# A change to a kernel

A Trainium2 kernel in raw Bass. Each change is traced through the code before it is run; then its result is given, and at the end why.

## The inputs

From the reference program:

~~~python
D_MODEL = 1024
BATCH = 1
SEQ = 4096
DEPTH = 1
CHUNK = 64
PLE_DIM = 256
GLA_HEADS = 4
GLA_DK = 64
GLA_DV = 128
GLA_WIDTH = GLA_HEADS * GLA_DV
GLA_QK = GLA_HEADS * GLA_DK
GATE_RANK = 16
GATE_TAU = 16.0
CONV_WIDTH = 512
CONV_K = 3
D_MIX = GLA_WIDTH + CONV_WIDTH
SPLITS = [GLA_QK, GLA_QK, GLA_WIDTH, GLA_WIDTH, GATE_RANK,
          CONV_WIDTH, CONV_WIDTH, CONV_WIDTH, CONV_WIDTH]
D_IN = int(sum(SPLITS))
EPS = 1e-6
kernel_name = "hybrid_gla_shortconv_block"
_drawn_inputs = setup_inputs
def setup_inputs(seed: int = 0) -> dict:
    key = jax.random.key(seed)
    ks = jax.random.split(key, 16)
    f32 = jnp.float32
    x = jax.random.normal(ks[0], (BATCH, SEQ, D_MODEL), f32)
    p = jax.random.normal(ks[1], (DEPTH, BATCH, SEQ, PLE_DIM), f32)
    norm_w = 1.0 + 0.02 * jax.random.normal(ks[2], (DEPTH, D_MODEL), f32)
    w_in = jax.random.normal(ks[3], (DEPTH, D_MODEL, D_IN), f32) * D_MODEL ** -0.5
    w_alpha_up = jax.random.normal(ks[4], (DEPTH, GATE_RANK, GLA_QK), f32) * GATE_RANK ** -0.5
    b_alpha = 0.5 + 0.1 * jax.random.normal(ks[5], (DEPTH, GLA_QK), f32)
    gla_norm_w = 1.0 + 0.02 * jax.random.normal(ks[6], (DEPTH, GLA_DV), f32)
    conv_w = jax.random.normal(ks[7], (DEPTH, CONV_K, CONV_WIDTH), f32) * CONV_K ** -0.5
    conv_b = 0.02 * jax.random.normal(ks[8], (DEPTH, CONV_WIDTH), f32)
    w_out = jax.random.normal(ks[9], (DEPTH, D_MIX, D_MODEL), f32) * D_MIX ** -0.5
    w_ple = jax.random.normal(ks[10], (DEPTH, PLE_DIM, D_MODEL), f32) * PLE_DIM ** -0.5
    w_ple_gate = jax.random.normal(ks[11], (DEPTH, D_MODEL, D_MODEL), f32) * D_MODEL ** -0.5
    b_ple_gate = 0.02 * jax.random.normal(ks[12], (DEPTH, D_MODEL), f32)
    final_norm_w = 1.0 + 0.02 * jax.random.normal(ks[13], (D_MODEL,), f32)
    return {"x": x, "p": p, "norm_w": norm_w, "w_in": w_in, "w_alpha_up": w_alpha_up,
            "b_alpha": b_alpha, "gla_norm_w": gla_norm_w, "conv_w": conv_w, "conv_b": conv_b,
            "w_out": w_out, "w_ple": w_ple, "w_ple_gate": w_ple_gate, "b_ple_gate": b_ple_gate,
            "final_norm_w": final_norm_w}
def setup_inputs(seed=0):
    import zlib
    import numpy as np
    out = dict(_drawn_inputs(seed))
    spreads = {}
    factors = {'norm_w': 2.899,
     'b_alpha': 3.218,
     'gla_norm_w': 178.832,
     'conv_b': 67.267,
     'b_ple_gate': 200.0,
     'final_norm_w': 20.592,
     'w_ple_gate': 30.256,
     'p': 7.363,
     'w_ple': 7.373}
    for name, (base, spread) in spreads.items():
        noise = np.random.default_rng([zlib.crc32(name.encode()), seed]).standard_normal(out[name].shape)
        drawn = base * np.exp(spread * noise) if base else spread * noise
        out[name] = __import__('jax').numpy.asarray(drawn.astype(out[name].dtype))
    for name, factor in factors.items():
        out[name] = (out[name] * factor).astype(out[name].dtype)
    return out
~~~

## The kernel

This version passes the check below. Parts that the changes do not touch are left out, as marked.

~~~python
from contextlib import ExitStack
import concourse.bass as bass
from concourse import mybir
P = 128
D_MODEL, SEQ = 1024, 4096
TB = 512
NB = SEQ // TB
KT = D_MODEL // P
HEADS, DK, DV = 4, 64, 128
QK, RANK, CHUNK = HEADS * DK, 16, 64
KA = QK + RANK
TT = TB // P
NCH = TB // CHUNK
PLE_K = 2
UP = 96
# ... lines 16 to 18 left out
HALF_A, HALF_B = slice(0, TB // 2), slice(TB // 2, TB)
BIG = D_MODEL * 4
ROW = TB * 4
# ... lines 22 to 26 left out
LOG_EXP = "natural_log_exp_and_others"
V_NORM, V_GLA, V_CW, V_CB, V_BG, V_FIN = 0, 8, 9, 21, 25, 33
N_VEC = 41
# ... lines 30 to 32 left out
P1, P6, P7, P2, P5, P3, P4 = range(7)
NP = NB // 2
STEPS = 3 * NP
CONV_STEPS = 2 * NP
Q11, Q12, Q21, Q22 = range(4)
OPERAND = (Q11, Q11, Q12, Q21, Q11, Q22, Q21)
A_BANK = (2, 0, 1, 5)
C_BANK = (6, 3, 4, 7)
CC, CU, GC, CB = range(4)
HT = TB // 2
# ... lines 43 to 48 stand in the diff
MAIN = (0, 1, 2)
O_BANK = (3, 4)
DS_BANK = (5, 6)
SMALL = 7
STAT = 5
H_SCALED, H_DONE = 1, 2
TILES = {GLA: 14}
# ... lines 56 to 62 stand in the diff
          out, y_scratch, h_scratch, n_scratch, w_scratch, g_scratch):
    with ExitStack() as ctx:
        def sb(name, shape, dt=F32):
            return ctx.enter_context(nc.sbuf_tensor(name, shape, dt))
        def sem(name):
# ... lines 68 to 70 left out
        ps = [ctx.enter_context(nc.psum_tensor(f"bank{i}", [P, 512], F32)) for i in range(8)]
# ... lines 72 to 74 left out
        XH = sb("XH", [P, KT, TB], F32R)
        xl_at = (nc.sbuf_base + 31) // 32 * 32
        XL = sb("XL", [P, KT, TB], F32R)
        XHg = over("XHg", [P, 2, 4, HT], xh_at, F32R)
        XLg = over("XLg", [P, 2, 4, HT], xl_at, F32R)
        WPH = over("WPH", [P, PLE_K, KT, P], xh_at + 4 * ROW, F32R)
        WPL = over("WPL", [P, PLE_K, KT, P], xl_at + 4 * ROW, F32R)
        at = (nc.sbuf_base + 31) // 32 * 32
        sb("region", [P, 78080 // 4])
        vec = sb("vec", [P, N_VEC])
        eps = sb("eps", [P, 1])
        mask_at = (nc.sbuf_base + 31) // 32 * 32
        mask = sb("mask", [P, P + 2])
        ones = sb("ones", [P, P], F32R)
# ... lines 89 to 91 left out
        WC = over("WC", [P, 7, 4, 2, 4, P], w_at, F32R)
        VH = over("VH", [P, 4, KT, P], w_at, F32R)
        VL = over("VL", [P, 4, KT, P], w_at + 4 * BIG, F32R)
        KAH = over("KAH", [P, KT, KA], w_at + 8 * BIG, F32R)
        KAL = over("KAL", [P, KT, KA], w_at + 8 * BIG + KT * KA * 4, F32R)
        qg_at = w_at + 8 * BIG + 2 * KT * KA * 4
        QG = over("QG", [P, 6, 2, KT, P], qg_at, F32R)
        L = over("L", [P, TT, QK], qg_at + 12 * BIG)
        v_sb = over("v_sb", [P, TT, HEADS * DV], qg_at + 13 * BIG)
        bias = over("bias", [P, QK], qg_at + 15 * BIG)
# ... lines 102 to 106 left out
        raws = (raw, raw_odd)
# ... lines 108 to 156 left out
        acc = over("acc", [P, 2, TB], at + 29 * ROW)
        total = over("total", [P, TB], at + 31 * ROW)
        total_lo = over("total_lo", [P, TB], at + 31 * ROW, F32R)
        total_hi = over("total_hi", [P, TB], at + 32 * ROW, F32R)
        R_out = over("R_out", [P, TB], at + 33 * ROW)
        p_raw = over("p_raw", [P, PLE_K, TB], at + 34 * ROW)
        PL = over("PL", [P, PLE_K, TB], at + 34 * ROW, F32R)
# ... lines 164 to 179 left out
        first_sq, first_sum, first_mean, first_root = (sem(f"first_{i}") for i in ("sq", "sum", "mean", "root"))
# ... lines 181 to 226 left out
        prep_stored = [sem(f"prep_stored{i}") for i in range(6)]
# ... lines 228 to 247 left out
        rows_stored = [sem(f"rows_stored{i}") for i in range(8)]
# ... lines 249 to 252 left out
        gx_lo = sem("gx_lo")
        g_prod = sem("g_prod")
        g_copied = sem("g_copied")
        g_sum = sem("g_sum")
# ... lines 257 to 260 left out
        g_sq = sem("g_sq")
        g_acc = sem("g_acc")
        g_t1, g_t2, g_t3, g_t4 = (sem(f"g_t{i}") for i in (1, 2, 3, 4))
        out_sum = sem("out_sum")
        out_sum_hi = sem("out_sum_hi")
        out_split = sem("out_split")
        out_mean = sem("out_mean")
        out_root = sem("out_root")
        out_rstd = sem("out_rstd")
        out_norm = sem("out_norm")
# ... lines 271 to 323 left out
        h_count = 16 * NB * KT // 8
# ... lines 325 to 340 left out
        def square_place(b, u):
            if u in FIRST_SQUARE:
                return acc[:, RESULT[u // 2][0]]
            return osq[:, ADDED.index(u) % 2]
        def wait_prepared(eng, phases):
            for i in range(6):
                if phases < 4:
                    eng.wait_ge(prep_stored[i], 16 * 4 * phases * PREP_STORES[i])
                else:
                    eng.wait_ge(prep_stored[i], 16 * 4 * (3 * PREP_STORES[i] + LATE_STORES[i]))
        block = ctx.enter_context(nc.Block())
        @block.sync
        def _(sp):
# ... lines 354 to 359 left out
            def store_heads(b):
                for h in range(HEADS):
                    sp.wait_ge(head_step, 2 * (4 * b + h) + H_DONE)
                    tokens = slice(h % 2 * TB // 2, (h % 2 + 1) * TB // 2)
                    sp.dma_start(y_scratch[b, :, h // 2 * 2:h // 2 * 2 + 2, tokens],
# ... lines 365 to 374 left out
            def load_weights(ph, i):
                sp.dma_start(WC[:, i].bitcast(F32), w_scratch[ph, i].rearrange("p (q h k c) -> p q h k c", q=4, h=2, k=4)
                             ).then_inc(w_chunk[i], 16)
            def first_weights():
# ... lines 379 to 384 left out
                load_weights(0, P2)
                wait_tile(sp, GLA, NB - 1, 11)
                load_weights(0, P5)
                wait_tile(sp, GLA, NB - 1, 13)
                load_weights(0, P3)
                sp.wait_ge(ds_done, NCH * NB)
                sp.wait_ge(gm_done, NB)
                load_weights(0, P4)
            def next_weights(g, i):
                if g % NP < NP - 1:
# ... lines 395 to 403 stand in the diff
                sp.dma_start(y_scratch[2 * (g % NP) + t, :, 4 + 2 * (g // NP) + jj], y_sb[:, n % 2]).then_inc(
                    y_stored[n % 2], 16)
            def conv(g):
                if g > 0:
                    store_y(g - 1, 2, 1, 0)
# ... lines 409 to 412 left out
                next_weights(g, P2)
                store_y(g, 0, 0, 0)
                next_weights(g, P5)
                next_weights(g, P3)
                store_y(g, 1, 0, 1)
                next_weights(g, P4)
# ... lines 419 to 425 left out
            def store_h(n):
                b, m = tile_of(n)
                sp.wait_ge(c_out, c_count(CONV_STEPS) + n + 1)
                sp.dma_start(h_scratch[b, :, m], xt[:, n % 8]).then_inc(rows_stored[n % 8], 16)
                if n + 6 < 16 * NP:
                    if n >= 2:
                        sp.wait_ge(rows_stored[(n + 6) % 8], 16 * ((n + 6) // 8))
                    load_xt(n + 6)
            def out_proj(g):
# ... lines 435 to 440 left out
                if g == STEPS - 1:
# ... lines 442 to 449 left out
                if g == STEPS - 1:
                    sp.wait_ge(sx_lo, 2 * (7 * g + P5 + 1))
                    for c in range(8):
                        sp.wait_ge(rows_stored[c], 16 * 2 * (NP - 1))
# ... lines 454 to 467 left out
            def store_out(b, odd):
                for c in range(4):
                    sp.wait_ge(out_norm, 8 * b + 2 * c + 2)
                    sp.dma_start(out[b, :, 2 * c:2 * c + 2], raws[odd][:, 2 * c:2 * c + 2]).then_inc(
                        rows_stored[c], 16)
            def gate(b):
                if b == 0:
                    for c in range(8):
                        sp.wait_ge(rows_stored[c], h_count)
                else:
                    store_out(b - 1, (b - 1) % 2)
                if b < NB - 1:
                    if b > 0:
                        for c in range(4):
                            sp.wait_ge(rows_stored[c], h_count + 16 * b)
                    load_raw(raws[(b + 1) % 2], h_scratch[b + 1], NB + b + 1)
# ... lines 484 to 494 left out
            sp.dma_start(vec[:], vectors).then_inc(consts_loaded, 16)
            sp.dma_start(mask[:], masks[:, 0:P + 2]).then_inc(consts_loaded, 16)
            sp.dma_start(ident[:], masks[:, P + 2:]).then_inc(consts_loaded, 16)
            sp.dma_start(bias[:], b_alpha).then_inc(consts_loaded, 16)
# ... lines 499 to 507 left out
            first_weights()
            store_heads(NB - 1)
            for g in range(CONV_STEPS):
                conv(g)
            for g in range(CONV_STEPS, STEPS):
# ... lines 513 to 521 stand in the diff
            pool.memset(eps[:], EPS).then_inc(memsets, 1)
            pool.memset(hist[:, NCH - 1], 0.0).then_inc(memsets, 1)
            for pair in range(2):
                pool.memset(q_diag[pair][:], 0.0).then_inc(memsets, 1)
            pool.memset(wup_raw[:], 0.0).then_inc(memsets, 1)
# ... lines 527 to 537 left out
            for n in range(N_W):
# ... lines 539 to 556 left out
                elif n < W_Q:
                    hi, lo = VH[:, n - W_V], VL[:, n - W_V]
                    src = source_tile.rearrange("p (k c) -> p k c", k=KT)
# ... lines 560 to 566 left out
                else:
                    pool.tensor_scalar(hi, src, 1.0, 0.0, ALU.mult, ALU.add).then_inc(w_hi, 1)
# ... lines 569 to 576 left out
            def split(n, ph, q, made, i, j, hi_before):
                buf, hi = buffers_of(ph)
                if hi_before > 0:
                    pool.wait_ge(prep_stored[5], 16 * hi_before)
                pool.tensor_scalar(hi[:], buf[:, j], 1.0, 0.0, ALU.mult, ALU.add).then_inc(prep_done, 1)
                pool.wait_ge(prep_done, 18 * n + made + 1)
                part = slice(2 * q * TB, 2 * q * TB + TB)
                pool.dma_start(w_scratch[ph, i, :, part], hi[:].bitcast(F32)).then_inc(prep_stored[5], 16)
# ... lines 585 to 587 left out
                pool.dma_start(w_scratch[ph, i, :, part], buf[:, j]).then_inc(prep_stored[j], 16)
            def prep_load(ph, q):
# ... lines 590 to 592 left out
                if n > 0:
                    pool.wait_ge(prep_stored[0], 16 * n)
                    pool.wait_ge(prep_stored[1], 16 * n)
                    pool.wait_ge(prep_stored[2], 16 * 2 * n)
                    pool.wait_ge(prep_stored[3], 16 * 2 * n)
# ... lines 598 to 601 left out
            def prep_part(ph, q, i):
                n = 4 * ph + q
                if i == 0:
                    pool.wait_ge(prep_loaded[0], 16 * (n + 1))
                    pool.wait_ge(prep_loaded[1], 16 * (n + 1))
                    if n > 0:
                        pool.wait_ge(prep_stored[4], 16 * n)
# ... lines 609 to 613 left out
                elif i == 2:
                    pool.wait_ge(prep_stored[2], 16 * (2 * n + 1))
# ... lines 616 to 619 left out
                elif i == 4:
                    pool.wait_ge(prep_stored[3], 16 * (2 * n + 1))
# ... lines 622 to 627 left out
            def late_load(q):
# ... lines 629 to 633 left out
                else:
                    pool.wait_ge(prep_stored[2], 16 * (24 + 2 * q))
                    pool.wait_ge(prep_stored[3], 16 * (24 + q))
                pool.dma_start(PB_late[:, 0:2], first.rearrange("p (h c) -> p h c", h=2)).then_inc(prep_loaded[0], 16)
                pool.dma_start(PB_late[:, 2:4], second.rearrange("p (h c) -> p h c", h=2)).then_inc(prep_loaded[1], 16)
            def late_part(q, i):
                made = 12 * q
                if i == 0:
                    pool.wait_ge(prep_loaded[0], 16 * (12 + q + 1))
                    pool.wait_ge(prep_loaded[1], 16 * (12 + q + 1))
                    if q > 0:
                        pool.wait_ge(prep_stored[4], 16 * (12 + q))
# ... lines 646 to 648 left out
                elif i == 1:
                    pool.wait_ge(prep_stored[2], 16 * (24 + 2 * q + 1))
# ... lines 651 to 664 left out
            def piece(n, src, raw_buf, hi_buf, hi_dst, lo_dst):
# ... lines 666 to 669 left out
                pool.tensor_scalar(hi_buf, raw_buf, 1.0, 0.0, ALU.mult, ALU.add).then_inc(tile_split, 1)
# ... lines 671 to 684 left out
            def prep_tile(m):
                if m == 0:
                    wait_prepared(pool, 4)
                columns = slice(m * D_MODEL, (m + 1) * D_MODEL)
# ... lines 689 to 700 left out
            def load_quadrant(g, quadrant):
                half, t = quadrant // 2, quadrant % 2
                b = 2 * (g % NP) + t
# ... lines 704 to 709 left out
            def difference(g, a, b, made):
                for h in range(2):
                    k = slice(2 * h, 2 * h + 2)
# ... lines 713 to 720 left out
            load_quadrant(0, Q21)
            for g in range(STEPS):
                s = 7 * g
                pool.wait_ge(rq_loaded[Q12], 16 * (g + 1))
# ... lines 725 to 735 stand in the diff
                pool.wait_ge(t4_made, 2 * (g + 1))
                difference(g, Q11, Q11, t1_made)
                if g == STEPS - 1:
                    continue
                if g == CONV_STEPS - 1:
                    for c in range(2):
                        pool.wait_ge(y_stored[c], y_count(NP + 1))
# ... lines 743 to 747 left out
                split_waits(s + P5)
                load_quadrant(g + 1, Q11)
                if g in GATE_SLOTS:
                    gate_parts(g, 1)
                split_waits(s + P3)
                pool.wait_ge(t1_made, 2 * (g + 1))
                load_quadrant(g + 1, Q22)
                if g in GATE_SLOTS:
                    gate_parts(g, 2)
                split_waits(s + P4)
                load_quadrant(g + 1, Q21)
        @block.tensor
        def _(pe):
            def big_tile(phase, b, i, acc_ap, products, after=None, waits=None):
# ... lines 762 to 765 left out
                for k in range(KT):
# ... lines 767 to 781 left out
                    mm = nc.tensor.matmul(acc_ap, hl[0], hl[1], start=False, stop=(k == KT - 1))
                    if last:
                        mm.then_inc(x_free, 1)
                    elif k == KT - 1:
                        mm.then_inc(tile_done[phase], 1)
# ... lines 787 to 818 left out
            def v_tile(b, t, after=None):
# ... lines 820 to 823 left out
                bank = main_bank(b, v_place(b, t))[:, :].rearrange("p (s c) -> p s c", s=4)
# ... lines 825 to 830 left out
            def pair_out(b, pair, c):
# ... lines 832 to 836 left out
                bank = ps[O_BANK[half]][:].rearrange("p (h c t) -> p h c t", h=2, c=NCH // 2)
                mm = nc.tensor.matmul(bank[:, :, c % (NCH // 2)], hist[:, c, pair], q_diag[pair][:, c],
                                      start=True, stop=True)
                if c % (NCH // 2) == NCH // 2 - 1:
                    mm.then_inc(o_done, 1)
# ... lines 842 to 855 left out
            def turn_a(b):
# ... lines 857 to 861 left out
                for t in range(TT):
                    mm = nc.tensor.transpose(ps[SMALL][0:UP, t * P:t * P + P], a_rep[:, t], ident[:])
                mm.then_inc(aT_done, 1)
            def logits(b, i):
                for t in range(2 * i, 2 * i + 2):
                    mm = nc.tensor.matmul(ps[SMALL][:, (t % 2) * QK:(t % 2) * QK + QK],
                                          aT[:, t * P:t * P + P], wup[:], start=True, stop=True)
                mm.then_inc(z_done, 1)
# ... lines 870 to 873 left out
            def chunk_sums(b):
                for f in range(2):
                    for t in range(TT):
                        mm = nc.tensor.matmul(ps[SMALL][:, f * NCH + 2 * t:f * NCH + 2 * t + 2],
                                              L[:, t, f * P:f * P + P], member, start=True, stop=True)
                mm.then_inc(gm_done, 1)
            def increments(b, group):
                for h in range(HEADS):
                    for ch in range(GROUP * group, GROUP * group + GROUP):
                        rows = slice(CHUNK * (ch % 2), CHUNK * (ch % 2) + CHUNK)
                        mm = nc.tensor.matmul(
# ... lines 885 to 887 left out
                        if h == HEADS - 1:
                            mm.then_inc(ds_done, 1)
# ... lines 890 to 967 left out
            def stage_of(g, i, hook):
                s = 7 * g + i
                for q in range(4):
                    if g % NP == 0 and q == 0:
                        pe.wait_ge(w_chunk[i], 16 * (g // NP + 1))
                    bank = ps[(A_BANK if i in (P1, P6, P7, P4) else C_BANK)[q]]
                    wait_bank(g, i, q)
                    for k in range(4):
                        if q == 0 and k % 2 == 0:
                            pe.wait_ge(sx_hi, 2 * s + k // 2 + 1)
                        xh, xl = XH[:, slot(s) + k], XL[:, slot(s) + k]
                        nc.tensor.matmul(bank[:], WC[:, i, q, 0, k], xh, start=(k == 0 and i in (P1, P2, P5)),
                                         stop=False, skip_group_check=True)
                        nc.tensor.matmul(bank[:], WC[:, i, q, 1, k], xh, start=False, stop=False,
                                         skip_group_check=True)
                        if q == 0 and k % 2 == 0:
                            pe.wait_ge(sx_lo, 2 * s + k // 2 + 1)
                        mm = nc.tensor.matmul(bank[:], WC[:, i, q, 0, k], xl, start=False, stop=(k == 3),
                                              skip_group_check=True)
                        if q == 3:
                            mm.then_inc(sx_free, 1)
                        elif k == 3:
                            mm.then_inc(product_done, 1)
                        if hook is not None:
                            hook(16 * i + 4 * q + k)
            def wait_bank(g, i, q):
# ... lines 994 to 1016 left out
                elif i == P2:
                    pe.wait_ge(c_out, c12(g - 1, q))
                elif i == P5:
                    pe.wait_ge(c_out, c11(g, q))
                elif i == P3:
# ... lines 1022 to 1038 left out
            def wait_out_read(bank):
                if bank in A_BANK:
                    pe.wait_ge(c_out, c21(STEPS - 1, A_BANK.index(bank)))
                else:
                    pe.wait_ge(c_out, c12(STEPS - 1, C_BANK.index(bank)))
            def gate_product(b, i):
                z = 7 * b + i
                banks = GATE_A if i in (P1, P6, P7, P4) else GATE_C
                for q in range(4):
                    if b == 0 and q == 0:
                        pe.wait_ge(w_chunk[i], 16 * 4)
                    if q % 2 == 0:
                        wait_gate_bank(b, i, q // 2)
                    if q == 0:
# ... lines 1053 to 1067 stand in the diff
                    wait_out_read((GATE_A if i == P1 else GATE_C)[pair])
                elif i == P1:
                    pe.wait_ge(g_sig, 8 * (b - 1) + 7 + pair)
                elif i == P2:
                    pe.wait_ge(g_sum, 6 * (b - 1) + 5 + pair)
# ... lines 1073 to 1076 left out
                elif i == P5:
                    pe.wait_ge(g_sum, 6 * b + 1 + pair)
                elif i == P3:
                    pe.wait_ge(g_sum, 6 * b + 3 + pair)
                else:
                    pe.wait_ge(g_copied, 6 * b + 5 + pair)
            def ple_unit(b, u):
                n = 8 * b + u
                if n == 0:
                    pe.wait_ge(wp_loaded, 32)
                if u == 0:
                    pe.wait_ge(p_hi, b + 1)
                    pe.wait_ge(p_lo, b + 1)
                if n < 3:
                    wait_out_read(PLE_BANK[n])
                else:
                    pe.wait_ge(g_scaled, n - 2)
                t, half = RESULT[u // 2]
                tokens = slice(t * HT, t * HT + HT)
                for j in range(2):
                    m = 4 * half + 2 * (u % 2) + j
                    acc_ap = ps[PLE_BANK[n % 3]][:, j * HT:j * HT + HT]
                    for k in range(PLE_K):
                        nc.tensor.matmul(acc_ap, WPH[:, k, m], PH[:, k, tokens], start=(k == 0), stop=False)
                        nc.tensor.matmul(acc_ap, WPL[:, k, m], PH[:, k, tokens], start=False, stop=False)
                        mm = nc.tensor.matmul(acc_ap, WPH[:, k, m], PL[:, k, tokens], start=False,
                                              stop=(k == PLE_K - 1))
                mm.then_inc(ple_done, 1)
            def gate(b):
                gate_product(b, P1)
                gate_product(b, P6)
# ... lines 1108 to 1127 stand in the diff
            first_mean_of(HALF_A).then_inc(first_mean, 1)
            pe.wait_ge(suffix_ready, 1)
            over_blocks(pe, gla, apart=2)
            for g in range(STEPS):
# ... lines 1132 to 1138 stand in the diff
                for k in range(KT):
                    act.wait_ge(n_ready, 8 * step + k + 1)
                    if not (isinstance(step, int) and step == 0):
                        act.wait_ge(x_free, 8 * (step - 1) + k + 1)
                    nc.scalar.activation(XH[:, k], src[:, k], ACT.Copy).then_inc(x_hi, 1)
# ... lines 1144 to 1154 left out
            def x_rms(s):
                act.wait_ge(x_mean, s + 1)
                nc.scalar.activation(R[:], ps[SMALL][:], ACT.Ln, bias=eps[:], scale=1.0 / D_MODEL).then_inc(
                    x_root, 1)
                act.wait_ge(x_root, s + 1)
                nc.scalar.activation(R[:], R[:], ACT.Exp, scale=-0.5).then_inc(x_rstd, 1)
# ... lines 1161 to 1165 left out
            def first_rms(half, mean, root, rstd):
                act.wait_ge(mean, 1)
                nc.scalar.activation(R[:, half], ps[SMALL][:, half], ACT.Ln, bias=eps[:], scale=1.0 / D_MODEL
                                     ).then_inc(root, 1)
                act.wait_ge(root, 1)
                nc.scalar.activation(R[:, half], R[:, half], ACT.Exp, scale=-0.5).then_inc(rstd, 1)
            def evacuate(b, i, dst, src, func=ACT.Copy, scale=1.0):
                wait_tile(act, GLA, b, i)
                nc.scalar.activation(dst, src, func, scale=scale).then_inc(evacuated, 1)
            def ka_out(b, t):
# ... lines 1176 to 1179 left out
                bank = ps[MAIN[ka_place(b, t) % 3]]
# ... lines 1181 to 1188 left out
            def q_out(b, t):
# ... lines 1190 to 1192 left out
                for odd in range(2):
                    rows = slice(DK * odd, DK * odd + DK)
                    mm = nc.scalar.activation(
                        q_diag[t][rows, :, odd], ps[MAIN[(8 + t) % 3]][rows, :].rearrange("p (c t) -> p c t", c=NCH),
                        ACT.Copy, scale=DK ** -0.5)
                mm.then_inc(evacuated, 1)
# ... lines 1199 to 1208 left out
            def head_rms(b, h):
# ... lines 1210 to 1212 left out
                nc.scalar.activation(rt[:], ps[SMALL][:], ACT.Ln, bias=eps[:], scale=1.0 / DV).then_inc(
                    head_root, 1)
                act.wait_ge(head_root, 4 * b + h + 1)
                nc.scalar.activation(rt[:], rt[:], ACT.Exp, scale=-0.5).then_inc(head_rstd, 1)
# ... lines 1217 to 1221 left out
            def log_sigmoid(b):
                act.wait_ge(z_neg, b + 1)
                nc.scalar.activation(tmp[:], tmp[:], ACT.Exp).then_inc(z_exp, 1)
            def log_sigmoid_ln(b):
                act.wait_ge(z_exp, b + 1)
                nc.scalar.activation(tmp[:], tmp[:], ACT.Ln, bias=1.0).then_inc(z_log, 1)
            def decay_out(b, i):
                act.wait_ge(cum_done, 2 * b + i + 1)
                nc.scalar.activation(tmp[:, i], ps[SMALL][:], ACT.Exp).then_inc(decay, 1)
            def gamma_out(b):
# ... lines 1232 to 1234 left out
                nc.scalar.activation(gamma[:].rearrange("p f c -> p (f c)"), ps[SMALL][:, 0:2 * NCH],
                                     ACT.Exp).then_inc(gamma_ready, 1)
# ... lines 1237 to 1332 left out
            def last_low(g):
                wait_product(act, 7 * g + P4, CC)
                act.wait_ge(u_made, 3 * (g + 1))
                nc.scalar.activation(ccs[:], ps[A_BANK[CC]][:], ACT.Copy).then_inc(low_out, 1)
                wait_product(act, 7 * g + P4, GC)
# ... lines 1338 to 1390 left out
            def gate_hi(z):
# ... lines 1392 to 1405 left out
                if z < 2:
                    act.wait_ge(sx_free, 4 * (7 * STEPS - 1))
                else:
                    act.wait_ge(g_prod, 4 * (z - 1))
                nc.scalar.activation(XHg[:, z % 2], gate_operand(z), ACT.Copy).then_inc(gx_hi, 1)
            def gate_copy(b, i, pair):
                act.wait_ge(g_prod, 4 * (7 * b + i) + 2 * pair + 2)
                if i == P7:
                    act.wait_ge(g_sum, 6 * b + 1 + pair)
                elif b == 0:
                    act.wait_ge(xt_e, 12 * NP)
                elif i == P1:
                    act.wait_ge(g_sum, 6 * (b - 1) + 3 + pair)
                else:
                    act.wait_ge(g_sum, 6 * (b - 1) + 5 + pair)
                nc.scalar.activation((EBg if i == P6 else EAg)[:, pair], ps[GATE_A[pair]][:], ACT.Copy).then_inc(
                    g_copied, 1)
            def sigmoid(b, u):
                n = 8 * b + u
                tile = gt[:, n % 3]
                if u < 6:
                    act.wait_ge(g_sum, 6 * b + u + 1)
                    src = tile
                else:
                    act.wait_ge(g_prod, 4 * (7 * b + P4) + 2 * (u - 6) + 2)
                    act.wait_ge(g_mixed, n - 2)
                    src = ps[GATE_A[u - 6]][:]
                half = RESULT[u // 2][1]
                for j in range(2):
                    m = 4 * half + 2 * (u % 2) + j
                    mm = nc.scalar.activation(two(tile)[:, j], two(src)[:, j], ACT.Sigmoid,
                                              bias=vec[:, V_BG + m:V_BG + m + 1])
                mm.then_inc(g_sig, 1)
            def gate_square(b, u):
                act.wait_ge(g_mixed, 8 * b + u + 1)
                if u in FIRST_SQUARE:
                    if b > 0:
                        act.wait_ge(out_sum, b)
                else:
                    n = 6 * b + ADDED.index(u)
                    if n >= 2:
                        act.wait_ge(g_acc, n - 1)
                nc.scalar.activation(two(square_place(b, u)), unit_view(raws[b % 2], u), ACT.Square).then_inc(g_sq, 1)
            def gate(b):
# ... lines 1450 to 1456 left out
                gate_hi(z + P2)
                split_p_hi(b)
                if b > 0:
                    nc.scalar.preload_act_table_set(LOG_EXP)
                    out_rms(b - 1)
                gate_hi(z + P5)
                sigmoid(b, 0)
                gate_copy(b, P7, 0)
                sigmoid(b, 1)
                gate_copy(b, P7, 1)
                gate_hi(z + P3)
                gate_square(b, 0)
                gate_square(b, 1)
                sigmoid(b, 2)
                sigmoid(b, 3)
                gate_hi(z + P4)
                gate_square(b, 2)
# ... lines 1474 to 1488 stand in the diff
                    out_root, 1)
                act.wait_ge(out_root, b + 1)
                nc.scalar.activation(R_out[:], R_out[:], ACT.Exp, scale=-0.5).then_inc(out_rstd, 1)
            def value_hi(tiles):
                for i in tiles:
                    act.wait_ge(early_loaded[2 + i], 16)
                    nc.scalar.activation(VH[:, i], early_v[i].rearrange("p (k c) -> p k c", k=KT), ACT.Copy).then_inc(
                        v_hi, 1)
            act.wait_ge(memsets, 5)
            nc.scalar.preload_act_table_set(LOG_EXP)
            first_square(HALF_A, first_loaded, range(KT), first_sq)
# ... lines 1500 to 1507 left out
            for k in range(KT):
# ... lines 1509 to 1513 left out
            for k in range(KT):
# ... lines 1515 to 1517 left out
            act.wait_ge(up_loaded, 48)
            nc.scalar.activation(wup[:], wup_raw[:], ACT.Copy).then_inc(up_hi, 1)
            over_blocks(act, gla, apart=2)
            for g in range(STEPS):
# ... lines 1522 to 1528 stand in the diff
                for k in ks:
                    dve.wait_ge(x_hi, 8 * step + k + 1)
                    nc.vector.tensor_tensor(XL[:, k], src[:, k], XH[:, k].bitcast(F32), ALU.subtract).then_inc(
                        x_lo, 1)
# ... lines 1533 to 1542 left out
            def normalise(step, ks):
                for k in ks:
                    if k % 2 == 0:
                        dve.wait_ge(raw_loaded[k // 2], 16 * (step + 1))
                    nc.vector.scalar_tensor_tensor(out=raw[:, k], in0=raw[:, k],
                                                   scalar=vec[:, V_NORM + k:V_NORM + k + 1], in1=R[:],
                                                   op0=ALU.mult, op1=ALU.mult).then_inc(n_ready, 1)
# ... lines 1550 to 1553 left out
            def head(b, h):
                n = 4 * b + h
                pair, half = h // 2, h % 2
                tokens = slice(half * TB // 2, (half + 1) * TB // 2)
# ... lines 1558 to 1561 left out
                nc.vector.scalar_tensor_tensor(out=y_sb[:, h % 2], in0=ps[O_BANK[h % 2]][:],
                                               scalar=vec[:, V_GLA:V_GLA + 1], in1=rt[:],
                                               op0=ALU.mult, op1=ALU.mult).then_inc(head_step, 1)
                dve.wait_ge(head_step, 2 * n + H_SCALED)
                dve.wait_ge(evacuated, 14 * b + 12 + 2 * pair)
                nc.vector.tensor_tensor(flat, flat, sg[:, 2 * pair:2 * pair + 2, tokens], ALU.mult).then_inc(
# ... lines 1568 to 1573 left out
            def add_bias(b, i):
# ... lines 1575 to 1577 left out
                nc.vector.tensor_tensor(L[:, 2 * i:2 * i + 2], ps[SMALL][:].rearrange("p (t c) -> p t c", t=2),
                                        bias[:].unsqueeze(1).broadcast_to([P, 2, QK]), ALU.add).then_inc(z_ready, 1)
            def minus_abs(b):
# ... lines 1581 to 1584 left out
                nc.vector.scalar_tensor_tensor(out=tmp[:].rearrange("p i c -> p (i c)"), in0=z, scalar=-1.0,
                                               in1=z, op0=ALU.mult, op1=ALU.min).then_inc(z_neg, 1)
# ... lines 1587 to 1601 left out
            def decay_k(b, i):
                dve.wait_ge(decay, 2 * b + i + 1)
                k = ka_sb[:, 2 * i:2 * i + 2, 0:QK]
                nc.vector.tensor_tensor(k, k, tmp[:, i].rearrange("p (t c) -> p t c", t=2), ALU.mult).then_inc(
                    kdec, 1)
            def state(b, ch):
# ... lines 1608 to 1614 left out
                for f in range(2):
                    nc.vector.scalar_tensor_tensor(out=hist[:, ch, f], in0=hist[:, (ch - 1) % NCH, f],
                                                   scalar=gamma[:, f, ch:ch + 1],
                                                   in1=ps[DS_BANK[ch % 2]][:, ds_cols(ch, f)],
                                                   op0=ALU.mult, op1=ALU.add).then_inc(s_updated, 1)
# ... lines 1620 to 1685 left out
            def make_t4(g):
                for h in range(2):
                    k = slice(2 * h, 2 * h + 2)
                    dve.wait_ge(t2_made, 2 * g + h + 1)
                    dve.wait_ge(sx_lo, 2 * (7 * g + P2) + h + 1)
# ... lines 1691 to 1696 left out
            def product_of(g, n, count, jj, t):
                dve.wait_ge(c_out, count)
                nc.vector.tensor_tensor(u[:, jj, 2 + t * TB:2 + t * TB + TB], ccs[:], cus[:], ALU.mult).then_inc(
# ... lines 1700 to 1735 left out
            def low_gate(g):
                wait_product(dve, 7 * g + P4, CB)
                nc.vector.tensor_tensor(cv[:], cv[:], ps[A_BANK[CB]][:], ALU.mult).then_inc(c_out, 1)
# ... lines 1739 to 1803 left out
            def add_products(g, c, i, qs=range(4)):
                for q in qs:
# ... lines 1806 to 1811 left out
                    bank = (A_BANK if c == 3 else C_BANK)[q]
                    nc.vector.tensor_tensor(xt[:, n % 8], xt[:, n % 8], ps[bank][:], ALU.add).then_inc(c_out, 1)
# ... lines 1814 to 1846 left out
            def gate_t3(b):
# ... lines 1848 to 1852 left out
                if b == 0:
                    dve.wait_ge(xt_e, 12 * (NP - 1) + 8)
                else:
                    dve.wait_ge(gx_lo, 7 * (b - 1) + P5 + 1)
                nc.vector.tensor_tensor(TA[:], quadrant(src, Q22), quadrant(src, Q12), ALU.subtract).then_inc(g_t3, 1)
            def gate_t2(b):
# ... lines 1859 to 1861 left out
                if b > 0:
                    dve.wait_ge(gx_lo, 7 * (b - 1) + P4 + 1)
                nc.vector.tensor_tensor(TB_[:], TA[:], quadrant(raws[b % 2], Q11), ALU.add).then_inc(g_t2, 1)
            def gate_t1_t4(b):
                src = raws[b % 2]
                dve.wait_ge(gx_lo, 7 * b + P7 + 1)
# ... lines 1868 to 1870 left out
            def gate_lo(z):
# ... lines 1872 to 1874 left out
                nc.vector.tensor_tensor(XLg[:, z % 2], gate_operand(z), XHg[:, z % 2].bitcast(F32),
                                        ALU.subtract).then_inc(gx_lo, 1)
            def gate_sum(b, u):
                n, pair = 8 * b + u, u % 2
                if n == 0:
                    for c in range(8):
                        dve.wait_ge(rows_stored[c], h_count)
                if n >= 3:
                    dve.wait_ge(g_mixed, n - 2)
                dve.wait_ge(g_prod, 4 * (7 * b + (P2, P5, P3)[u // 2]) + 2 * pair + 2)
                other = EBg if u >= 4 else EAg
                dve.wait_ge(g_copied, 6 * b + (1, 5, 3)[u // 2] + pair)
                nc.vector.tensor_tensor(gt[:, n % 3], ps[GATE_C[pair]][:], other[:, pair], ALU.add).then_inc(g_sum, 1)
            def gate_mix(b, u):
# ... lines 1889 to 1891 left out
                nc.vector.tensor_tensor(gt[:, n % 3], gt[:, n % 3], ps[PLE_BANK[n % 3]][:], ALU.mult).then_inc(
                    g_scaled, 1)
                dve.wait_ge(g_scaled, n + 1)
                here = unit_view(raws[b % 2], u)
                nc.vector.tensor_tensor(here, here, two(gt[:, n % 3]), ALU.add).then_inc(g_mixed, 1)
            def add_square(b, u):
                n = 6 * b + ADDED.index(u)
                dve.wait_ge(g_sq, 8 * b + u + 1)
                if n > 0:
                    dve.wait_ge(g_acc, n)
                here = acc[:, RESULT[u // 2][0]]
                nc.vector.tensor_tensor(here, here, square_place(b, u), ALU.add).then_inc(g_acc, 1)
            def gate_total(b):
                dve.wait_ge(g_acc, 6 * (b + 1))
                if b > 0:
                    dve.wait_ge(out_mean, b)
# ... lines 1908 to 1915 stand in the diff
                nc.vector.tensor_tensor(total_lo[:], total[:], total_hi[:].bitcast(F32), ALU.subtract).then_inc(
                    out_split, 1)
            def gate(b):
                z = 7 * b
                gate_lo(z + P6)
                gate_lo(z + P7)
                gate_t1_t4(b)
                gate_lo(z + P2)
                split_p_lo(b)
                if b > 0:
                    dve.wait_ge(out_rstd, b)
                    final_norm(b - 1, range(4))
                gate_lo(z + P5)
                if b > 0:
                    final_norm(b - 1, range(4, 8))
                gate_sum(b, 0)
                gate_sum(b, 1)
                gate_lo(z + P3)
# ... lines 1934 to 1938 left out
                gate_lo(z + P4)
# ... lines 1940 to 1945 left out
                gate_lo(z + 7)
                gate_mix(b, 4)
                gate_mix(b, 5)
                gate_t2(b + 1)
                add_square(b, 4)
# ... lines 1951 to 1959 stand in the diff
                                                   scalar=vec[:, V_FIN + m:V_FIN + m + 1], in1=R_out[:],
                                                   op0=ALU.mult, op1=ALU.mult).then_inc(out_norm, 1)
            def first_sums(half, k, squared, summed):
                dve.wait_ge(squared, k + 1)
                if k > 1:
# ... lines 1965 to 1967 left out
            def first_normalise(half, k, done):
                nc.vector.scalar_tensor_tensor(out=raw[:, k, half], in0=raw[:, k, half],
                                               scalar=vec[:, V_NORM + k:V_NORM + k + 1], in1=R[:, half],
                                               op0=ALU.mult, op1=ALU.mult).then_inc(done, 1)
# ... lines 1972 to 1976 left out
            for k in range(1, KT):
# ... lines 1978 to 1980 left out
            for k in range(KT + FIRST_AHEAD):
                if k < KT:
# ... lines 1983 to 1985 left out
                if 1 <= k < KT:
                    first_sums(HALF_B, k, x_sq, x_sum)
            dve.wait_ge(x_rstd, 1)
            for k in range(KT + FIRST_AHEAD):
                if k < KT:
# ... lines 1991 to 1993 left out
            for i in range(4 - V_BY_DVE, 4):
                dve.wait_ge(v_hi, i + 1)
                nc.vector.tensor_tensor(VL[:, i], early_v[i].rearrange("p (k c) -> p k c", k=KT),
                                        VH[:, i].bitcast(F32), ALU.subtract).then_inc(v_lo, 1)
            dve.wait_ge(up_hi, 1)
            rows = slice(64, 64 + RANK)
# ... lines 2000 to 2002 left out
            make_t2(0)
            for g in range(CONV_STEPS):
                conv(g)
            for g in range(CONV_STEPS, STEPS):
# ... lines 2007 to 2014 stand in the diff
    import concourse.bacc as bacc
    from concourse.bass_utils import run_bass_kernel_spmd
    def blocks(a):
        return np.ascontiguousarray(np.asarray(a).reshape(NB, TB, -1, P).transpose(0, 3, 2, 1))
# ... lines 2019 to 2026 left out
    ka = np.concatenate([k, a], axis=1).reshape(KT, P, KA).transpose(1, 0, 2)
    conv = np.stack([m.reshape(D_MODEL, 4, P) for m in (cc, cu, gc, cb)], axis=2).reshape(D_MODEL, 4 * 512)
    ple = np.asarray(w_ple)[0].reshape(PLE_K, P, D_MODEL)
# ... lines 2030 to 2049 left out
    args.append(nc.dram_tensor("out_dram", (NB, P, KT, TB), F32, kind="ExternalOutput").ap())
    args.append(nc.dram_tensor("y_scratch", (NB, P, KT, TB), F32).ap())
    args.append(nc.dram_tensor("h_scratch", (NB, P, KT, TB), F32).ap())
# ... lines 2053 to 2059 left out
~~~

## The check

Each version is built for the chip and then run in the instruction-level simulator with its race detector on. The run must end, and the outputs must be finite and agree with the reference within bounds. A version can fail by a data race, a semaphore race, a deadlock, NaN or inf, wrong values, a read of memory that it has not written, or a refusal by the build. The simulator fills memory that was never written with NaN and refuses most reads of bytes that still belong to an earlier tile.

## Change 1, to the kernel above

~~~diff
--- before.py
+++ after.py
@@ -43,6 +43,7 @@
 GATE_A = (3, 4)
 GATE_C = (0, 1)
 PLE_BANK = (6, 7, 2)
+LAST_STAT = (0, 5)
 RESULT = ((0, 0), (1, 1), (1, 0), (0, 1))
 FIRST_SQUARE = (0, 2)
 ADDED = (1, 3, 4, 5, 6, 7)
@@ -56,7 +57,8 @@
 PREP_STORES = (1, 1, 2, 2, 1, 7)
 PLAIN = ((P1, 0, 0), (P2, 0, 1), (P4, 1, 1))
 STRIPS = 4 * 2 * len(PLAIN)
-GATE_SLOTS = {NB: (1, 1, 1), NB + 1: (5, 3, 1), NB + 2: (5, 2, 1)}
+STRIPS_OF = (0, 4, 4, 4, 3, 3, 3, 3)
+GATE_SLOTS = {NB: (1, 1, 1), NB + 1: (5, 3, 0), NB + 2: (5, 1, 1), NB + 3: (2,)}
 LATE_STORES = (0, 0, 2, 1, 1, 4)
 C_W0, C_W1, C_W2, C_GATED = range(1, 5)
 def build(nc, xb, pb, w_ka, w_in, w_out, w_gate, w_ple, w_up, b_alpha, vectors, masks,
@@ -395,9 +397,14 @@
                     return
                 sp.wait_ge(sx_free, 4 * (7 * g + i + 1))
                 if i == P1:
-                    wait_prepared(sp, g // NP + 2)
-                    if g == STEPS - 1:
+                    if g < STEPS - 1:
+                        wait_prepared(sp, g // NP + 2)
+                    else:
                         sp.wait_ge(tile_stored, 16 * 2 * STRIPS)
+                        sp.wait_ge(prep_stored[2], 16 * (24 + 8))
+                        sp.wait_ge(prep_stored[5], 16 * (84 + 14))
+                if i == P5 and g == STEPS - 1:
+                    wait_prepared(sp, 4)
                 load_weights(g // NP + 1, i)
             def store_y(g, n, jj, t):
                 sp.wait_ge(conv_step, conv_done(g, n))
@@ -513,9 +520,14 @@
                 out_proj(g)
             for b in range(NB):
                 gate(b)
-            store_out(NB - 1, 1)
+            for n, t in enumerate((1, 0)):
+                tokens = slice(t * HT, t * HT + HT)
+                for c in range(4):
+                    m = slice(2 * c, 2 * c + 2)
+                    sp.wait_ge(out_norm, 8 * (NB - 1 + n) + 2 * c + 2)
+                    sp.dma_start(out[NB - 1, :, m, tokens], raws[(NB - 1) % 2][:, m, tokens]).then_inc(rows_stored[c], 16)
             for c in range(4):
-                sp.wait_ge(rows_stored[c], h_count + 16 * NB)
+                sp.wait_ge(rows_stored[c], h_count + 16 * (NB + 1))
         @block.gpsimd
         def _(pool):
             pool.memset(ones[:].bitcast(F32), 1.0).then_inc(memsets, 1)
@@ -725,11 +737,11 @@
                 pool.wait_ge(rq_loaded[Q22], 16 * (g + 1))
                 difference(g, Q12, Q12, t3_made)
                 if is_conv(g):
-                    for n in range(3 * g, 3 * g + 3):
+                    for n in range(sum(STRIPS_OF[:g]), sum(STRIPS_OF[:g + 1])):
                         strip(n)
-                elif g in GATE_SLOTS:
+                else:
                     gate_parts(g, 0)
-                elif g == STEPS - 1:
+                if g == STEPS - 1:
                     for n in range(PLE_K):
                         prep_tile(n)
                 split_waits(s + P6)
@@ -1053,15 +1065,19 @@
                         pe.wait_ge(gx_hi, z + 1)
                     acc_ap = ps[banks[q // 2]][:, q % 2 * HT:q % 2 * HT + HT]
                     for k in range(4):
-                        xh, xl = XHg[:, z % 2, k], XLg[:, z % 2, k]
+                        xh = XHg[:, z % 2, k]
                         nc.tensor.matmul(acc_ap, WC[:, i, q, 0, k], xh, start=(k == 0 and q % 2 == 0 and i in (P1, P2, P5)),
                                          stop=False, skip_group_check=True)
                         nc.tensor.matmul(acc_ap, WC[:, i, q, 1, k], xh, start=False, stop=False,
                                          skip_group_check=True)
-                        if q == 0 and k == 0:
-                            pe.wait_ge(gx_lo, z + 1)
-                        mm = nc.tensor.matmul(acc_ap, WC[:, i, q, 0, k], xl, start=False, stop=(k == 3),
-                                              skip_group_check=True)
+                        if q > 0:
+                            mm = nc.tensor.matmul(acc_ap, WC[:, i, q, 0, k], XLg[:, z % 2, k], start=False, stop=(k == 3),
+                                                  skip_group_check=True)
+                    if q == 0:
+                        pe.wait_ge(gx_lo, z + 1)
+                        for k in range(4):
+                            mm = nc.tensor.matmul(acc_ap, WC[:, i, q, 0, k], XLg[:, z % 2, k], start=False, stop=(k == 3),
+                                                  skip_group_check=True)
                     mm.then_inc(g_prod, 1)
             def wait_gate_bank(b, i, pair):
                 if i in (P1, P2) and b == 0:
@@ -1108,20 +1124,37 @@
                 if b > 0:
                     out_stats(b - 1)
                 gate_product(b, P7)
-                for c, i in enumerate((P2, P5, P3, P4)):
+                for c, i in enumerate((P2, P5, P3)):
                     gate_product(b, i)
                     ple_unit(b, 2 * c)
                     ple_unit(b, 2 * c + 1)
+                if b < NB - 1:
+                    gate_product(b, P4)
+                ple_unit(b, 6)
+                ple_unit(b, 7)
+                if b == NB - 1:
+                    gate_product(b, P4)
             def out_stats(b):
                 if b == 0:
                     wait_out_read(STAT)
-                if b == NB - 1:
-                    pe.wait_ge(out_sum, NB)
-                    nc.tensor.matmul(ps[STAT][:], ones[:].bitcast(F32), total[:], start=True, stop=True).then_inc(
-                        out_mean, 1)
-                    return
                 pe.wait_ge(out_split, b + 1)
                 mean_of_split(STAT, total_hi[:], total_lo[:]).then_inc(out_mean, 1)
+            def last_stats():
+                b = NB - 1
+                def product(t, squares, start, stop):
+                    bank = ps[LAST_STAT[t]][:, t * HT:t * HT + HT]
+                    for j in range(2):
+                        mm = nc.tensor.matmul(bank, ones[:].bitcast(F32), squares[:, j * HT:j * HT + HT],
+                                              start=(start and j == 0), stop=(stop and j == 1))
+                    return mm
+                pe.wait_ge(g_acc, 6 * b + 4)
+                product(1, acc[:, 1], True, True).then_inc(out_mean, 1)
+                pe.wait_ge(g_sum, 6 * b + 5)
+                product(0, acc[:, 0], True, False)
+                pe.wait_ge(g_sq, 8 * b + 7)
+                product(0, square_place(b, 6), False, False)
+                pe.wait_ge(g_sq, 8 * b + 8)
+                product(0, square_place(b, 7), False, True).then_inc(out_mean, 1)
             pe.wait_ge(memsets, 5)
             pe.wait_ge(consts_loaded, 64)
             pe.wait_ge(first_sum, 7)
@@ -1132,7 +1165,7 @@
                 step(g)
             for b in range(NB):
                 gate(b)
-            out_stats(NB - 1)
+            last_stats()
         @block.scalar
         def _(act):
             def split_hi(step, src):
@@ -1474,15 +1507,31 @@
                 gate_square(b, 3)
                 sigmoid(b, 4)
                 sigmoid(b, 5)
+                if b == NB - 1:
+                    gate_square(b, 4)
+                    gate_square(b, 5)
+                    sigmoid(b, 6)
+                    gate_square(b, 6)
+                    sigmoid(b, 7)
+                    nc.scalar.preload_act_table_set(LOG_EXP)
+                    last_rms(1, NB)
+                    gate_square(b, 7)
+                    last_rms(0, NB + 1)
+                    return
                 gate_hi(z + 7)
                 sigmoid(b, 6)
                 gate_square(b, 4)
                 sigmoid(b, 7)
-                if b == NB - 1:
-                    nc.scalar.preload_act_table_set(LOG_EXP)
                 gate_square(b, 5)
                 gate_square(b, 6)
                 gate_square(b, 7)
+            def last_rms(t, n):
+                tokens = slice(t * HT, t * HT + HT)
+                act.wait_ge(out_mean, n)
+                nc.scalar.activation(R_out[:, tokens], ps[LAST_STAT[t]][:, tokens], ACT.Ln, bias=eps[:],
+                                     scale=1.0 / D_MODEL).then_inc(out_root, 1)
+                act.wait_ge(out_root, n)
+                nc.scalar.activation(R_out[:, tokens], R_out[:, tokens], ACT.Exp, scale=-0.5).then_inc(out_rstd, 1)
             def out_rms(b):
                 act.wait_ge(out_mean, b + 1)
                 nc.scalar.activation(R_out[:], ps[STAT][:], ACT.Ln, bias=eps[:], scale=1.0 / D_MODEL).then_inc(
@@ -1522,7 +1571,6 @@
                 step(g)
             for b in range(NB):
                 gate(b)
-            out_rms(NB - 1)
         @block.vector
         def _(dve):
             def split_lo(step, src, ks=range(KT)):
@@ -1908,8 +1956,6 @@
                 halves = acc[:].rearrange("p t (j c) -> p t j c", j=2)
                 nc.vector.tensor_tensor(total[:].rearrange("p (t c) -> p t c", t=2), halves[:, :, 0], halves[:, :, 1],
                                         ALU.add).then_inc(out_sum, 1)
-                if b == NB - 1:
-                    return
                 dve.wait_ge(out_sum, b + 1)
                 nc.vector.tensor_copy(total_hi[:], total[:]).then_inc(out_sum_hi, 1)
                 dve.wait_ge(out_sum_hi, b + 1)
@@ -1951,9 +1997,17 @@
                 add_square(b, 5)
                 gate_mix(b, 6)
                 gate_mix(b, 7)
+                if b == NB - 1:
+                    return
                 add_square(b, 6)
                 add_square(b, 7)
                 gate_total(b)
+            def last_norm(t):
+                tokens = slice(t * HT, t * HT + HT)
+                for m in range(KT):
+                    here = raws[(NB - 1) % 2][:, m, tokens]
+                    nc.vector.scalar_tensor_tensor(out=here, in0=here, scalar=vec[:, V_FIN + m:V_FIN + m + 1],
+                                                   in1=R_out[:, tokens], op0=ALU.mult, op1=ALU.mult).then_inc(out_norm, 1)
             def final_norm(b, tiles):
                 for m in tiles:
                     nc.vector.scalar_tensor_tensor(out=raws[b % 2][:, m], in0=raws[b % 2][:, m],
@@ -2007,8 +2061,9 @@
                 out_proj(g)
             for b in range(NB):
                 gate(b)
-            dve.wait_ge(out_rstd, NB)
-            final_norm(NB - 1, range(KT))
+            for n, t in enumerate((1, 0)):
+                dve.wait_ge(out_rstd, NB + n)
+                last_norm(t)
 def kernel(x, p, norm_w, w_in, w_alpha_up, b_alpha, gla_norm_w, conv_w, conv_b,
            w_out, w_ple, w_ple_gate, b_ple_gate, final_norm_w):
     import numpy as np
~~~

### Trace

1. Hunks in order.
 - `LAST_STAT = (0, 5)` names two PSUM banks.
 - `STRIPS_OF` and `GATE_SLOTS` redistribute pool work over steps.
 - `next_weights` splits the last phase's wait into `prep_stored[2]`, `prep_stored[5]`, and a full wait at P5.
 - The sync tail stores the last block in token halves on `rows_stored[0..3]`.
 - The pool loop uses `STRIPS_OF`, calls `gate_parts(g, 0)` at every later step, and makes `prep_tile` independent of it.
 - `gate_product` moves the q 0 low products after the high ones.
 - PE `gate` swaps P4 with units 6 and 7 in the last block; `last_stats` replaces `out_stats(NB - 1)`.
 - ScalarE gains `last_rms`; VectorE skips `total` in the last block and gains `last_norm`.

2. Pool counts. NB is 8, NP 4, CONV_STEPS 8, STEPS 12. `STRIPS` is 4*2*3 = 24, and `STRIPS_OF` sums to 0+4+4+4+3+3+3+3 = 24. Its ranges are empty at g 0, 0..3 at g 1, 12..14 at g 4, and 21..23 at g 7: each strip once. Old slots total 3+9+8 = 20; new ones 3+8+7+2 = 20. Step 11 leaves by `continue` before `gate_parts(g, 1)`, so the one-entry tuple `(2,)` is indexed only at 0. The bodies of `strip` and `gate_parts` are left out.

3. Does the partial wait at P1 admit a weight load too early? From `PREP_STORES` and `LATE_STORES`, the full totals are 16*4*(6+2) = 16*32 for `prep_stored[2]` and 16*4*(21+4) = 16*100 for `prep_stored[5]`. So the new wait takes all of sem 2 and 98 of 100 high stores. `split` waits `prep_stored[5]` at `hi_before` before rewriting `hi`, which suggests one high store at a time; the late calls that fix this are left out. Each late quarter has four high stores, and four lows spread 2, 1, 1 over sems 2, 3, 4. What may remain is two high stores and the lows on sems 3 and 4 of quarter 3. P1, P2 and P4 are the `PLAIN` strips, covered by the full `tile_stored` wait. P6 and P7 load before P5, so they must be the first two late products. `late_part` waits sem 2 at `24 + 2 * q + 1` when i is 1, consistent with two consecutive stores from buffer 2; which products they are is not printed. P5, P3 and P4 follow the full wait.

4. Can that wait hang? Pool issues its late work itself, and `gate_parts(11, 0)` stands before `prep_tile`, whose `wait_prepared(pool, 4)` needs those stores. With 18 of 20 slots before g 11, the remaining two precede it in pool order. No printed line makes them need the last SP loads. Aliases of the late buffers with gate buffers are left out.

5. Low products in `gate_product`. At q 0, four k trips issue high products, then `gx_lo` is waited once, then four low products; the last carries `stop` and `g_prod`. At q 1..3, `mm` is the low product at k 3. `start` falls only at k 0 of even q in P1, P2, P5. It clears the bank's bits, so q 1 overwrites its own columns; the Trainium skill's PSUM page gives that rule. Every product is present once, and `mm` is always bound.

6. Does delaying P4 in the last block deadlock? PE order is P3, units 4, 5, 6, 7, P4. At b 7, unit 6 is n 62 and waits `g_scaled` 60, which is mix 3; unit 7 waits 61, mix 4. Mix 4 needs unit 4 and sigmoid 4, which needs `gate_sum` 4 from P3. None needs P4. ScalarE then runs squares 4 and 5 after mixes 4 and 5; sigmoid 6 waits P4 and `g_mixed` 60. VectorE adds squares 4 and 5, then mixes 6 and 7. ScalarE's square 6 waits mix 6, which waits sigmoid 6, already issued. `last_rms(1)` needs `g_acc` 46, already reached by adds 1, 3, 4, 5. The chain advances. ScalarE no longer calls `gate_hi(z + 7)` while VectorE still calls `gate_lo(z + 7)`; z + 7 is 56, past the last product, just as `gate_t2(b + 1)` names block 8. The guards of both are in omitted lines, so this stays an unseen dependency.

7. Are the statistics complete? `RESULT` puts units 0, 1, 6, 7 in half 0 and 2..5 in half 1. At `g_acc` 6b+4, adds 1, 3, 4, 5 have completed: `acc[:, 1]` holds units 2..5, and `acc[:, 0]` holds 0 and 1. Half 0 adds `square_place` 6 and 7, which are `osq` 0 and 1, after `g_sq` 8b+7 and 8b+8. Both column halves j accumulate, so all eight m tiles count. `start` is true only for the first matmul in each bank and `stop` for the last. Operands are fp32 `ones` and squares, like the removed product.

8. Bank hazards. Bank 0 is `GATE_C[0]`; its last reader is `gate_sum(b, 4)`, and PE waits `g_sum` 6b+5, exactly that increment. Bank 5 was read by `out_rms(6)`. VectorE waited `out_rstd` 7 before `final_norm(6)`, hence before the `g_acc` that PE waits for. `last_rms` reads bank 5 while PE writes bank 0: different banks, so no collision.

9. Buffer reuse. Square 6 rewrites `osq` 0 after `g_acc` 6b+3, the add of unit 4; square 7 rewrites `osq` 1 after 6b+4, the add of unit 5. R_out's old readers in `final_norm(6)` precede `g_acc` 6b+4, so `out_mean` orders ScalarE's new writes.

10. Final counters. `out_mean`, `out_root` and `out_rstd` have 7 from earlier blocks, then 8 and 9, matching NB and NB+1. `last_norm(1)` follows squares 2..5 on ScalarE through `out_rstd` 8; `last_norm(0)` follows square 7 through 9. VectorE's own earlier writes to these tiles are acknowledged through `g_mixed` on that path. The two R_out halves are disjoint.

11. Stores. `out_norm` is 56 before the tail; half 1 takes it to 64 and half 0 to 72. At n 0, c 3 SP waits 64; at n 1, c 0 it waits 66. Each DMA covers `[P, 2, HT]` already normalised. `rows_stored[c]` ends at `h_count` plus 16*(7+2), which is the new wait of NB+1.

12. Weighing: the tail's arithmetic, banks and order all close. The riskiest new access is the early loading of P6 and P7, closed by `prep_stored[2]` at 32 and `prep_stored[5]` at 98 if the late order is as the buffer waits indicate. Hidden aliases of the late buffers at step 11 are the residual risk. The forecast is a pass.

Verdict before the run: it passes the check (chance of passing: 75 in 100).

### Result

The version passed the check. It also gave the right result on a Trainium2 chip.

## Why change 1 passed

A near version failed with a data race:

~~~text
RaceCondition: Single-core race (core 0)
WRITE(R_out_117) without proper synchronization with prior op READ(R_out_117) which is DVE instruction #1566, but this WRITE is only synchronized with DVE instructions through #1558.
[cut]
~~~

From that version to this one:

~~~diff
--- before.py
+++ after.py
@@ -1572,5 +1572,4 @@
             for b in range(NB):
                 gate(b)
-            out_rms(NB - 1)
         @block.vector
         def _(dve):
~~~

The place that broke in the near version was `R_out` at the end of the last block. VectorE's `last_norm` reads it in halves, and ScalarE writes it in `last_rms`. In the passing version those are the last ScalarE writes: each half is written before `out_rstd` releases its reader, and the `HT`-wide halves do not overlap.

The near version differs only by `out_rms(NB - 1)` after ScalarE's gate loop. That call waits `out_mean` at 8, which `last_rms(1, NB)` has already passed. Its `ACT.Ln` then writes all of `R_out`, and nothing printed there waits on `out_norm`, so the eight reads of `last_norm(1)`, or those of `last_norm(0)`, may still be running.

The message fits: a WRITE to `R_out`, a prior DVE read #1566, and synchronization only through #1558. The gap is 8, the length of one `last_norm`. ScalarE's furthest acknowledgement of VectorE is `g_mixed` in `gate_square(b, 7)`, so #1558 is likely the final mix, #1566 the last read of `last_norm(1)` and the write that `Ln`. The deciding rule is the race detector's, from the message: a write must be ordered after earlier reads by another engine. Deleting the call removes that write. What the near version does on a chip was not run.

The trace in hindsight. The forecast was right. Steps 9 and 10 decided the `R_out` question: old readers end before `out_mean` releases the new writes, and the two halves are disjoint. They did not mention that `out_rms(NB - 1)` leaves ScalarE's tail, and step 1 lists only "ScalarE gains `last_rms`", so the hazard that the near run shows went unexamined. Step 12 ranked the early load of P6 and P7 higher. Steps 3 and 4 rested on left-out late calls and aliases, and step 6 on the unprinted guards of `gate_lo` and `gate_t2`; the pass settles those doubts for the simulator, and the chip run gave the right result.

To carry over. When a final whole-tile step is replaced by half-tile steps, check that the old call is gone from every engine's tail: its old wait count may already be met, and it can then overwrite a buffer whose new readers it does not wait for.
